# A change to a kernel

A Trainium2 kernel in raw Bass for eight cores. Each change is traced through the code before it is run; then its result is given, and at the end why.

## The reference

~~~python
import jax, jax.numpy as jnp
from jax import lax
import numpy as np
D_MODEL = 2048
BATCH = 8
SEQ = 2048
DEPTH = 4
CHUNK = 64
QBLK = 128
EPS = 1e-6
A_HEADS = 8
A_NOPE = 128
A_ROPE = 64
A_VDIM = 128
A_QLORA = 512
A_KVLORA = 256
ROPE_THETA = 10000.0
B_HEADS = 8
B_HDIM = 128
B_PREV = 8
B_BAND = (B_PREV + 1) * CHUNK
REL_CLIP = 128
SG_WIDTH = D_MODEL
SG_GROUPS = 8
SG_LEN = 128
A_WIDTH = A_HEADS * A_VDIM
B_WIDTH = B_HEADS * B_HDIM
AB_WIDTH = A_WIDTH + B_WIDTH
AB_IN = A_QLORA + A_KVLORA + A_ROPE + 3 * B_WIDTH + AB_WIDTH
N_EVEN = (DEPTH + 1) // 2
N_ODD = DEPTH // 2
kernel_name = "hybrid_mla_bandattn_gmlp_sandwich_adaln"
def rmsnorm(x, g):
    xf = x.astype(jnp.float32)
    y = xf * lax.rsqrt(jnp.mean(xf * xf, axis=-1, keepdims=True) + EPS)
    return y.astype(x.dtype) * g
def layernorm(x, g, b):
    xf = x.astype(jnp.float32)
    mu = jnp.mean(xf, axis=-1, keepdims=True)
    var = jnp.mean(jnp.square(xf - mu), axis=-1, keepdims=True)
    return ((xf - mu) * lax.rsqrt(var + EPS)).astype(x.dtype) * g + b
def rope(x, pos):
    half = x.shape[-1] // 2
    freqs = ROPE_THETA ** (-jnp.arange(half, dtype=jnp.float32) / half)
    ang = pos[:, None] * freqs[None, :]
    cos = jnp.cos(ang)[:, None, :].astype(x.dtype)
    sin = jnp.sin(ang)[:, None, :].astype(x.dtype)
    x1, x2 = x[..., :half], x[..., half:]
    return jnp.concatenate([x1 * cos - x2 * sin, x1 * sin + x2 * cos], axis=-1)
def chunk_causal_attention(q, k, v):
    bsz, s_len, h, dk = q.shape
    nb = s_len // QBLK
    scale = dk ** -0.5
    qb = q.reshape(bsz, nb, QBLK, h, dk).swapaxes(0, 1)
    kchunk = jnp.arange(s_len) // CHUNK
    def one(args):
        qi, i = args
        s = jnp.einsum('bqhd,bkhd->bhqk', qi, k, preferred_element_type=jnp.float32) * scale
        qchunk = (i * QBLK + jnp.arange(QBLK)) // CHUNK
        mask = kchunk[None, :] <= qchunk[:, None]
        p = jax.nn.softmax(jnp.where(mask, s, -jnp.inf), axis=-1)
        return jnp.einsum('bhqk,bkhd->bqhd', p.astype(v.dtype), v)
    o = lax.map(one, (qb, jnp.arange(nb)))
    return o.swapaxes(0, 1).reshape(bsz, s_len, h, v.shape[-1])
def chunk_band_attention(q, k, v, rel_table):
    bsz, s_len, h, d = q.shape
    nc = s_len // CHUNK
    scale = d ** -0.5
    pad = ((0, 0), (B_PREV * CHUNK, 0), (0, 0), (0, 0))
    kp = jnp.pad(k, pad)
    vp = jnp.pad(v, pad)
    rel = (B_PREV * CHUNK + jnp.arange(CHUNK))[:, None] - jnp.arange(B_BAND)[None, :]
    bias = rel_table[:, jnp.clip(rel, -REL_CLIP, REL_CLIP) + REL_CLIP].astype(jnp.float32)
    def one(i):
        qi = lax.dynamic_slice_in_dim(q, i * CHUNK, CHUNK, axis=1)
        kb = lax.dynamic_slice_in_dim(kp, i * CHUNK, B_BAND, axis=1)
        vb = lax.dynamic_slice_in_dim(vp, i * CHUNK, B_BAND, axis=1)
        s = jnp.einsum('bqhd,bkhd->bhqk', qi, kb, preferred_element_type=jnp.float32) * scale + bias[None]
        valid = (i - B_PREV) * CHUNK + jnp.arange(B_BAND) >= 0
        p = jax.nn.softmax(jnp.where(valid[None, None, None, :], s, -jnp.inf), axis=-1)
        return jnp.einsum('bhqk,bkhd->bqhd', p.astype(vb.dtype), vb)
    o = lax.map(one, jnp.arange(nc))
    return o.swapaxes(0, 1).reshape(bsz, s_len, h, d)
def mla_band_mixer(h, w_in, g_q, w_uq, g_kv, w_ukv, rel_table, w_out, pos):
    bsz, s_len, _ = h.shape
    z = h @ w_in
    o1 = A_QLORA
    o2 = o1 + A_KVLORA
    o3 = o2 + A_ROPE
    o4 = o3 + B_WIDTH
    o5 = o4 + B_WIDTH
    o6 = o5 + B_WIDTH
    cq, ckv, kr, bq, bk, bv, gate = jnp.split(z, [o1, o2, o3, o4, o5, o6], axis=-1)
    q = (rmsnorm(cq, g_q) @ w_uq).reshape(bsz, s_len, A_HEADS, A_NOPE + A_ROPE)
    q = jnp.concatenate([q[..., :A_NOPE], rope(q[..., A_NOPE:], pos)], axis=-1)
    kv = (rmsnorm(ckv, g_kv) @ w_ukv).reshape(bsz, s_len, A_HEADS, A_NOPE + A_VDIM)
    kr = rope(kr[:, :, None, :], pos)
    k = jnp.concatenate([kv[..., :A_NOPE], jnp.broadcast_to(kr, (bsz, s_len, A_HEADS, A_ROPE))], axis=-1)
    oa = chunk_causal_attention(q, k, kv[..., A_NOPE:]).reshape(bsz, s_len, A_WIDTH)
    shp = (bsz, s_len, B_HEADS, B_HDIM)
    ob = chunk_band_attention(bq.reshape(shp), bk.reshape(shp), bv.reshape(shp), rel_table)
    ob = ob.reshape(bsz, s_len, B_WIDTH)
    y = jnp.concatenate([oa, ob], axis=-1) * jax.nn.silu(gate)
    return y @ w_out
def spatial_gating_mixer(h, w_in, ln_g, ln_b, w_s, b_s, w_out):
    bsz, s_len, _ = h.shape
    u, v, gate = jnp.split(h @ w_in, 3, axis=-1)
    v = layernorm(v, ln_g, ln_b)
    n = s_len // SG_LEN
    dg = SG_WIDTH // SG_GROUPS
    v = v.reshape(bsz, n, SG_LEN, SG_GROUPS, dg)
    cpos = jnp.arange(SG_LEN) // CHUNK
    mask = cpos[None, :] <= cpos[:, None]
    ws = jnp.where(mask[None], w_s, jnp.zeros((), w_s.dtype))
    sv = jnp.einsum('gij,bnjgd->bnigd', ws, v) + b_s.T[:, :, None]
    y = u * sv.reshape(bsz, s_len, SG_WIDTH) * jax.nn.silu(gate)
    return y @ w_out
def setup_inputs(seed: int = 0) -> dict:
    key = jax.random.key(seed)
    ks = jax.random.split(key, 20)
    f32 = jnp.float32
    nrm = lambda k, shp, s: jax.random.normal(k, shp, f32) * s
    return {
        "x": nrm(ks[0], (BATCH, SEQ, D_MODEL), 1.0),
        "c": nrm(ks[1], (BATCH, D_MODEL), 1.0),
        "w_mod": nrm(ks[2], (DEPTH, D_MODEL, 3 * D_MODEL), 0.5 * D_MODEL ** -0.5),
        "b_mod": nrm(ks[3], (DEPTH, 3 * D_MODEL), 0.01),
        "g_pre": 1.0 + nrm(ks[4], (DEPTH, D_MODEL), 0.05),
        "g_post": 1.0 + nrm(ks[5], (DEPTH, D_MODEL), 0.05),
        "ab_w_in": nrm(ks[6], (N_EVEN, D_MODEL, AB_IN), D_MODEL ** -0.5),
        "a_g_q": 1.0 + nrm(ks[7], (N_EVEN, A_QLORA), 0.05),
        "a_w_uq": nrm(ks[8], (N_EVEN, A_QLORA, A_HEADS * (A_NOPE + A_ROPE)), A_QLORA ** -0.5),
        "a_g_kv": 1.0 + nrm(ks[9], (N_EVEN, A_KVLORA), 0.05),
        "a_w_ukv": nrm(ks[10], (N_EVEN, A_KVLORA, A_HEADS * (A_NOPE + A_VDIM)), A_KVLORA ** -0.5),
        "b_rel_bias": nrm(ks[11], (N_EVEN, B_HEADS, 2 * REL_CLIP + 1), 0.5),
        "ab_w_out": nrm(ks[12], (N_EVEN, AB_WIDTH, D_MODEL), AB_WIDTH ** -0.5),
        "sg_w_in": nrm(ks[13], (N_ODD, D_MODEL, 3 * SG_WIDTH), D_MODEL ** -0.5),
        "sg_ln_g": 1.0 + nrm(ks[14], (N_ODD, SG_WIDTH), 0.05),
        "sg_ln_b": nrm(ks[15], (N_ODD, SG_WIDTH), 0.01),
        "sg_w_s": nrm(ks[16], (N_ODD, SG_GROUPS, SG_LEN, SG_LEN), 0.5 * SG_LEN ** -0.5),
        "sg_b_s": 1.0 + nrm(ks[17], (N_ODD, SG_GROUPS, SG_LEN), 0.05),
        "sg_w_out": nrm(ks[18], (N_ODD, SG_WIDTH, D_MODEL), SG_WIDTH ** -0.5),
    }
def reference(x, c, w_mod, b_mod, g_pre, g_post, ab_w_in, a_g_q, a_w_uq, a_g_kv, a_w_ukv,
              b_rel_bias, ab_w_out, sg_w_in, sg_ln_g, sg_ln_b, sg_w_s, sg_b_s, sg_w_out):
    pos = jnp.arange(x.shape[1], dtype=jnp.float32)
    cs = jax.nn.silu(c)
    for l in range(DEPTH):
        mod = cs @ w_mod[l] + b_mod[l]
        shift, scale, gate = jnp.split(mod[:, None, :], 3, axis=-1)
        h = rmsnorm(x, g_pre[l]) * (1 + scale) + shift
        i = l // 2
        if l % 2 == 0:
            y = mla_band_mixer(h, ab_w_in[i], a_g_q[i], a_w_uq[i], a_g_kv[i], a_w_ukv[i],
                               b_rel_bias[i], ab_w_out[i], pos)
        else:
            y = spatial_gating_mixer(h, sg_w_in[i], sg_ln_g[i], sg_ln_b[i], sg_w_s[i],
                                     sg_b_s[i], sg_w_out[i])
        x = x + gate * rmsnorm(y, g_post[l])
    return x
~~~

## The kernel

This version passes the check below. Parts that the changes do not touch are left out, as marked.

~~~python
import numpy as np
from contextlib import ExitStack
import concourse.bass as bass
import concourse.mybir as mybir
from concourse.bass_utils import run_bass_kernel_spmd
F32 = mybir.dt.float32
BF16 = mybir.dt.bfloat16
AF = mybir.ActivationFunctionType
ALU = mybir.AluOpType
S = 2048
D = 2048
DEPTH = 4
# ... lines 13 to 30 left out
def _merge(d, s):
    for k, v in s.items():
        if d.get(k, 0) < v:
            d[k] = v
class Prog:
# ... lines 36 to 55 left out
    def _publish(self, r, w, wp, key, val):
        for t in r:
            if t.r.get(key, 0) < val:
# ... lines 59 to 65 left out
        for t in wp:
# ... lines 67 to 71 left out
            else:
                if t.w.get(key, 0) < val:
                    t.w[key] = val
    def op(self, eng, fn, r=(), w=(), wp=(), sig=True, dma=False):
# ... lines 76 to 79 left out
        wp = [u for t in wp for u in (t, *t.al)]
        mine = ()
        if eng != "pe":
            xs = [t for t in (*r, *w, *wp) if t.psum]
            if xs:
# ... lines 85 to 88 left out
                for t in xs:
                    for d_ in (t.w, t.r, t.pr):
                        for k, v in d_.items():
                            if k != eng and waits.get(k, 0) < v:
                                waits[k] = v
                own = waits.get(eng)
# ... lines 95 to 114 left out
        elif xs:
            ownv = max([t.ow[1] for t in xs if t.ow[0] == eng], default=0)
            for t in r:
                ownv = max(ownv, t.w.get(eng, 0))
            for t in w:
                if not t.psum:
                    ownv = max(ownv, t.w.get(eng, 0), t.r.get(eng, 0))
            for t in wp:
                ownv = max(ownv, t.r.get(eng, 0))
                if not t.closed:
                    ownv = max(ownv, t.pr.get(eng, 0))
# ... lines 126 to 129 left out
        if dma:
# ... lines 131 to 134 left out
            if self.dval[q][slot] > 0:
                waits[key] = max(waits.get(key, 0), self.dval[q][slot])
# ... lines 137 to 162 left out
    def emit(self, eng, e):
        seen = {}
        for waits, fn, inc in self.stream[eng]:
            for k, v in waits.items():
                if seen.get(k, 0) >= v:
# ... lines 168 to 174 left out
def build(depth=DEPTH):
# ... lines 176 to 210 left out
    with es:
# ... lines 212 to 214 left out
        G = [RG[r][:, 0:32768].rearrange("p (k t) -> p k t", t=2048) for r in range(2)]
# ... lines 216 to 245 left out
        def gt(r, ks, ts_):
            return [GT[r][k][t] for k in ks for t in ts_]
# ... lines 248 to 299 left out
        def dma(q, o, i, r=(), w=(), wp=()):
            P.op(q, lambda e: e.dma_start(out=o, in_=i), r=r, w=w, wp=wp, dma=True)
        def dmaT(o, i, r=(), w=(), wp=()):
            P.op("sp", lambda e: e.dma_start_transpose(out=o, in_=i), r=r, w=w, wp=wp, dma=True)
# ... lines 304 to 318 left out
        def wload(view, src, toks, behind=()):
            dma("pool", view, src.rearrange("(k p) c -> p k c", p=128), r=behind, w=toks)
        def strip_rows(v):
            return v.rearrange("(j c) -> j c", c=512).unsqueeze(1).to_broadcast([4, 32, 512])
        class Mods:
# ... lines 324 to 335 left out
            def load(self):
                if self.nl < len(self.loads) and self.nl < self.nop // self.nkc + len(self.bufs):
                    (l, k), j, kc = self.loads[self.nl]
                    buf, toks = self.bufs[self.nl % len(self.bufs)]
                    c0 = k * 2048 + j * 512
                    wload(buf.rearrange("p (k c) -> p k c", c=512), w_mod[l, kc * 128:(kc + self.nkc) * 128, c0:c0 + 512], toks)
                    self.nl += 1
                    self.at.append(self.clock)
            def op(self):
# ... lines 345 to 354 left out
                buf, toks = self.bufs[n % len(self.bufs)]
                if j == 0 and kc == 8:
                    dma("sp", self.rt, strip_rows(b_mod[l, k * 2048:(k + 1) * 2048]), w=self.rtt)
                w = buf[:, q * 512:(q + 1) * 512]
                sc = ccol_t[:, kc:kc + 1]
                if kc == 0:
                    ts("dve", acc[:], w, sc, None, ALU.mult, None, r=toks + [c_t], w=[acc_t])
                else:
                    stt("dve", acc[:], w, sc, acc[:], ALU.mult, ALU.add, r=toks + [c_t, acc_t], w=[acc_t])
# ... lines 364 to 376 left out
            def fin(self, b):
# ... lines 378 to 385 left out
                if j == 3:
                    if k:
                        dma("sp", acc[:], strip_rows(g_pre[l] if k == 1 else g_post[l]), w=[acc_t])
                    self.row = (l, k, self.clock + (self.lag if k else 0))
            def finish(self):
# ... lines 391 to 399 left out
                dma("sp", MODROW[l, k].rearrange("(j c) -> j c", c=512), rt[0:128:32, :], r=rtt, w=[MR_t[l][k]])
# ... lines 401 to 403 left out
        def consts():
            dma("sp", ccol_t[:], ccol[:, :], wp=[c_t])
            dma("sp", crep_t[:], crep[:, :], wp=[c_t])
# ... lines 407 to 412 left out
        def xbuf(t, hx):
# ... lines 414 to 418 left out
            return G[hx][:, 8 * k:8 * k + 8, 1024:1536].bitcast(F32), gt(hx, range(8 * k, 8 * k + 8), range(8, 12))
# ... lines 420 to 422 left out
        def load_ab(l):
            dma("sp", Rf(A_KB, 8), rep_row(MODROW[l, 1]), r=[MR_t[l][1]], w=RT(A_KB, 8))
            dma("sp", Rf(B_KB, 8), rep_row(MODROW[l, 0]), r=[MR_t[l][0]], w=RT(B_KB, 8))
# ... lines 426 to 430 left out
        def h_shift(x, xt, ht, htt, hr, t):
            tt("dve", b3(ht), x, b3(Rf(B_KB, 8)), ALU.add, r=xt + RT(B_KB, 8), w=htt)
            dmaT(G[hr][:, :, tile(t)], ht, r=htt, w=gt(hr, T16, [t]))
        def load_tile(t, hx, Xcur):
            x, xt = xbuf(t, hx)
            dma("sp", x, b3(Xcur[tile(t), :]), r=[X_t[id(Xcur)][t]], w=xt)
        def boundary(l, yr, ym, wout, corder, Xcur, Xnext, last, begun=None, odd=False, mid=None):
# ... lines 438 to 440 left out
            def chain_a(t):
# ... lines 442 to 446 left out
                act(G[yr][:, :, tile(t)], ps.rearrange("p (k c) -> p k c", c=128), AF.Square, r=pt, w=s_ + gt(yr, T16, [t]), accum=st[:, c:c + 1])
# ... lines 448 to 450 left out
                dma("sp", b3(Xnext[tile(t), :]), x, r=xt, w=[X_t[id(Xnext)][t]])
# ... lines 452 to 456 left out
            def chain_last(t):
# ... lines 458 to 467 left out
                for cg in range(4):
# ... lines 469 to 472 left out
                    dma("sp", b3(Xnext[tile(t), cg * 512:(cg + 1) * 512]), xv, r=xt, wp=[X_t[id(Xnext)][t]])
            if odd:
                loadx(0)
            dma("sp", Rf(0, 8), rep_row(MODROW[l, 2]), r=[MR_t[l][2]], w=RT(0, 8))
            loadx(1)
            for t in range(16):
# ... lines 479 to 481 left out
                for u, cgs in (((0, (0, 1)), (1, (0, 1)), (0, (2, 3))) if t == 0 else ((1, (2, 3)),) if t == 1 else ((t, corder),)) if begun else ((t, corder),):
                    for cg in cgs:
                        for n in range(begun.get(cg, 0) if begun and u == 0 else 0, 16):
# ... lines 485 to 507 left out
        def load_lowrank_rows(i):
            dma("sp", Wf(28, 2), rep_row(a_g_q[i]), w=WT(28, 2))
            dma("sp", Wf(30, 1), rep_row(a_g_kv[i]), w=WT(30, 1))
        def load_lowrank_rest(i):
            wload(Wb(0, 10).rearrange("p (k c) -> p k c", c=320), ab_w_in[i, :, 512:832], WT(0, 10))
            for kc in range(4):
                dma("pool", Wb(12 + kc, 1).rearrange("p (h c) -> p h c", c=64),
                    a_w_uq[i, kc * 128:(kc + 1) * 128, :].rearrange("p (h c) -> p h c", c=192)[:, :, 128:192], w=WT(12 + kc, 1))
        def cq_tile(t, hr, yr, wcq, wcqt, late=None, split=None):
# ... lines 517 to 520 left out
            sgt = gt(yr, [ch], range(4 * q, 4 * q + 4))
            if split is not None:
                sg, sgt = Wb(16 + k, 1), WT(16 + k, 1)
            def one(kc):
                mm(bank(b), G[hr][:, kc, tile(t)], wcq[:, kc, :], kc == 0, kc == 15, r=[GT[hr][kc][t]] + wcqt(kc), w=[PS_t[b]], sig=(kc == 15))
            def put():
                dmaT(G[yr][:, 12:16, tile(t)], sg, r=sgt, w=gt(yr, range(12, 16), [t]))
# ... lines 528 to 542 left out
        def ckv_pass(hr, yr):
            Y = G[yr]
# ... lines 545 to 554 left out
            def ckv(t):
                b = nb()
                for kc in range(16):
                    mm(bank(b)[:, 0:320], G[hr][:, kc, tile(t)], Wb(0, 10)[:, kc * 320:(kc + 1) * 320], kc == 0, kc == 15,
                       r=[GT[hr][kc][t]] + WT(0, 10), w=[PS_t[b]], sig=(kc == 15))
# ... lines 560 to 573 left out
            def qr(t):
# ... lines 575 to 589 left out
                dmaT(Y[:, 4:12, tile(t)], sv, r=svt, w=gt(yr, range(4, 12), [t]))
# ... lines 591 to 593 left out
        def even_layer(i, l, hr, mods, lowrank, wout, first_x):
            yr = 1 - hr
            H, Y = G[hr], G[yr]
# ... lines 597 to 599 left out
            def ldg(n):
                a = 16 + 8 * (n % 2) if n < 8 else 16 + 4 * (n % 2)
                wload(Wb(a, 4).rearrange("p (k c) -> p k c", c=128), w_in[:, 3904 + n * 128:4032 + n * 128], WT(a, 4))
            def ldw(n):
                if n < 8:
                    a = 16 + 8 * (n % 2)
                    wload(Wb(a + 4, 1).rearrange("p (k c) -> p k c", c=128), a_w_uq[i, :, n * 192:n * 192 + 128], WT(a + 4, 1))
                    wload(Wb(a + 5, 1).rearrange("p (k c) -> p k c", c=256), a_w_ukv[i, :, n * 256:(n + 1) * 256], WT(a + 5, 1))
                else:
                    m, p = n - 8, n % 2
                    for a, c0 in ((4 * p, 832), (8 + 4 * p, 1856)):
                        wload(Wb(a, 4).rearrange("p (k c) -> p k c", c=128), w_in[:, c0 + m * 128:c0 + (m + 1) * 128], WT(a, 4))
            def ldv(p):
                wload(Wb(24, 8).rearrange("p (k c) -> p k c", c=256), w_in[:, 2880 + p * 256:2880 + (p + 1) * 256], WT(24, 8))
            def ldtb(m):
                a = 24 + 2 * (m % 2)
                v = Rf(a, 2)[:, 0:384]
                dma("sp", v, tb43[i, m], w=RT(a, 2))
# ... lines 618 to 669 left out
            def rhs_h(kc, tg):
                return H[:, kc, tg * 512:(tg + 1) * 512], gt(hr, [kc], range(4 * tg, 4 * tg + 4))
            def rhs_cq(kc, tg):
                return Y[:, 12 + kc, tg * 512:(tg + 1) * 512], gt(yr, [12 + kc], range(4 * tg, 4 * tg + 4))
            def rhs_ckv(kc, tg):
                return Y[:, 8 + kc, tg * 512:(tg + 1) * 512], gt(yr, [8 + kc], range(4 * tg, 4 * tg + 4))
            def tgs(tg):
                return slice(tg * 512, (tg + 1) * 512)
            def gate_fill(n, tg):
# ... lines 679 to 681 left out
                for j in range(4):
                    for kc in range(16):
                        def f(b, last, t=4 * tg + j, j=j, kc=kc):
                            mm(bank(b)[:, j * 128:(j + 1) * 128], H[:, kc, tile(t)], wv[:, kc, :], kc == 0, kc == 15,
                               r=gt(hr, [kc], [t]) + WT(a, 4), w=[PS_t[b]], sig=last)
                        items.append((f, 0.26))
                def done(b):
# ... lines 689 to 692 left out
                    later.append([3, b, lambda: stt("dve", Y[:, yc[n], tgs(tg)], th, 1.0, bank(b), ALU.add, ALU.mult, r=[PS_t[b]] + tht,
                                                    w=gt(yr, [yc[n]], range(4 * tg, 4 * tg + 4))), (n, tg)])
# ... lines 695 to 700 left out
            def vbuf(n):
                p = n % 2
                if n >= 8 and (n - 8) % 4 < 2:
                    c0 = 14 * 2048 + 2064 * p
                    lin = gt(yr, [14, 15], T16) + [GX_t[yr]]
# ... lines 706 to 728 left out
            def va_fill(n, tg, eng="dve"):
# ... lines 730 to 733 left out
                for j in range(4):
                    for kc in range(2):
                        def f(b, last, j=j, kc=kc):
                            t = 4 * tg + j
                            lv, lt = Y[:, 8 + kc, tile(t)], gt(yr, [8 + kc], [t])
# ... lines 739 to 747 left out
            def vb_fill(p, t2):
                wv = Wb(24, 8).rearrange("p (k c) -> p k c", c=256)
                items = []
                for j in range(2):
                    for kc in range(16):
                        def f(b, last, j=j, kc=kc):
                            t = 2 * t2 + j
                            mm(bank(b)[:, j * 256:(j + 1) * 256], H[:, kc, tile(t)], wv[:, kc, :], kc == 0, kc == 15,
                               r=gt(hr, [kc], [t]) + WT(24, 8), w=[PS_t[b]], sig=last)
# ... lines 757 to 812 left out
            def load_wout(cg):
                wload(H[:, :, tgs(cg)], ab_w_out[i, :, tgs(cg)], gt(hr, T16, range(4 * cg, 4 * cg + 4)))
# ... lines 815 to 817 left out
            MB = Mods(mods[1], 1, [(RG[yr][:, Yb + 512 * k:Yb + 512 * k + 512], gt(yr, [12], range(4 * k, 4 * k + 4))) for k in range(4)],
                      RG[yr][:, Yb + 2048:Yb + 3072], gt(yr, [13], range(8)), RG[yr][:, Yb + 3072:Yb + 4096].bitcast(F32), gt(yr, [13], range(8, 16)), 4)
# ... lines 820 to 844 left out
            def s_stage(x):
# ... lines 846 to 852 left out
                if n < 8:
# ... lines 854 to 856 left out
                    mm(ps, Y[:, kc, tile(kt)], Y[:, rc, qs], False, True, r=gt(yr, [kc], [kt]) + gt(yr, [rc], range(4 * g, 4 * g + 4)), w=[PS_t[b]], sig=True)
# ... lines 858 to 896 left out
            def fin(n, g, pr):
# ... lines 898 to 912 left out
                if (n, g) in half:
                    dmaT(Y[:, yc[n], tgs(g)].rearrange("p (t d) -> p t d", d=128), sv, r=svt, w=gt(yr, [yc[n]], range(4 * g, 4 * g + 4)))
# ... lines 915 to 1004 left out
        def wv_load(i, cg, behind=()):
            a = 16 * (cg % 2)
            wload(Wb(a, 16).rearrange("p (k c) -> p k c", c=512), sg_w_in[i, :, 2048 + cg * 512:2048 + (cg + 1) * 512], WT(a, 16), behind)
        def odd_layer(i, l, hr, mods, next_wcq):
            yr = 1 - hr
            H, Y = G[hr], G[yr]
# ... lines 1011 to 1031 left out
            def setup(part):
# ... lines 1033 to 1041 left out
                dma("sp", lng, lng_col[:, i * 16:(i + 1) * 16], w=lt)
                dma("sp", lnb, lnb_col[:, i * 16:(i + 1) * 16], wp=lt)
                dma("pool", raw, sg_w_s[i].rearrange("g i j -> i g j"), w=rawt)
                dma("sp", bsr, rep_row(sg_b_s[i]), w=bsrt)
# ... lines 1046 to 1055 left out
            def v_tile(cg, t):
# ... lines 1057 to 1059 left out
                for kc in range(16):
                    mm(bank(b), H[:, kc, tile(t)], wv[:, kc, :], kc == 0, kc == 15, r=gt(hr, [kc], [t]) + WT(a, 16), w=[PS_t[b]], sig=(kc == 15))
                s_, stt_ = tmpb()
                act(s_, bank(b), AF.Copy, r=[PS_t[b]], w=stt_)
                dma("sp", VR[tile(t), cg * 512:(cg + 1) * 512], s_, r=stt_, wp=[VR_t[t]])
# ... lines 1065 to 1075 left out
            def v_load(t):
                a = 8 + 8 * (t % 2)
                dma("sp", Rf(a, 8), VR[tile(t), :], r=[VR_t[t]], w=RT(a, 8))
# ... lines 1079 to 1084 left out
            def mix(t):
                va = 24 + 4 * (t % 2)
                for q in range(4):
# ... lines 1088 to 1095 left out
                    for fc in fcs:
                        j = fc - 4 * q
                        src = bank(b)[:, j * 128:(j + 1) * 128]
                        if fc in late:
                            if tmp is None:
                                tmp, tmt = tmpb()
                            stt("dve", tmp[:, j * 128:(j + 1) * 128], src, lng[:, fc:fc + 1], E[:, fc, :], ALU.mult, ALU.add,
                                r=[PS_t[b]] + lt + Et, wp=tmt)
                        else:
                            stt("dve", Y[:, fc, tile(t)], src, lng[:, fc:fc + 1], E[:, fc, :], ALU.mult, ALU.add,
                                r=[PS_t[b]] + lt + Et, w=gt(yr, [fc], [t]))
                    if late:
                        j0, j1 = late[0] - 4 * q, late[-1] - 4 * q + 1
                        yv = Y[:, 4 * q + j0:4 * q + j1, tile(t)]
                        yt = gt(yr, late, [t])
# ... lines 1111 to 1115 left out
            def pair_load(pr):
                u, ut, g, gtt = pair_views(pr)
                wload(u, w_in[:, pr * 256:(pr + 1) * 256], ut)
                wload(g, w_in[:, 4096 + pr * 256:4096 + (pr + 1) * 256], gtt)
            def unit(fc, tg):
# ... lines 1121 to 1125 left out
                for b, wv, wt in ((bg, g, gtt), (bu, u, ut)):
                    for kc in range(16):
                        mm(bank(b), wv[:, kc, cs], H[:, kc, rs], kc == 0, kc == 15, r=gt(hr, [kc], range(4 * tg, 4 * tg + 4)) + wt, w=[PS_t[b]], sig=(kc == 15))
# ... lines 1129 to 1132 left out
                if nd:
                    yv = Y[:, fc, tg * 512:tg * 512 + nd * 128]
                    yt = gt(yr, [fc], range(4 * tg, 4 * tg + nd))
                    tt("pool", sg[:, 0:nd * 128], sg[:, 0:nd * 128], yv, ALU.mult, r=sgt + yt, w=sgt)
                tt("dve", Y[:, fc, rs], bank(bu), sg, ALU.mult, r=[PS_t[bu]] + sgt, w=gt(yr, [fc], ts_))
# ... lines 1138 to 1173 left out
            for p in range(12):
                steps = 16 if p < 4 else 8
                for s in range(steps):
                    if (p, s) == (3, 8):
                        tk["v"] = False
                    if p < 11 and s == (1 if p > 3 else 5 if p == 3 else 3):
                        next_weights(p)
                    if p < 4:
                        v_tile(p, s)
                        if (p, s) in SETUP:
                            setup(SETUP.index((p, s)))
                        if p == 3:
                            if s == 2:
                                v_load(0)
                                v_load(1)
                            if s >= 9 and s % 2 == 1:
                                v_norm((s - 9) // 2)
                                v_load((s - 9) // 2 + 2)
                                if s >= 11:
                                    mix((s - 11) // 2)
                                    state["mix"] += 1
                    else:
                        pr = p - 4
                        pump(p, s, True)
                        if p == 9 and s == 7:
                            wload(Rb(24, 16).rearrange("p (k c) -> p k c", c=512), sg_w_out[i, :, 1024:1536], RT(24, 16))
                        if pr < 7:
                            unit(2 * pr + s // 4, s % 4)
                        else:
                            unit(2 * pr + s % 2, s // 2)
                            if s == 0:
                                wload(Wb(0, 16).rearrange("p (k c) -> p k c", c=512), sg_w_out[i, :, 1536:2048], WT(0, 16))
                            if s % 2 == 1:
                                tg = s // 2
                                if tg < 2:
                                    wload(H[:, :, tg * 512:(tg + 1) * 512], sg_w_out[i, :, tg * 512:(tg + 1) * 512], gt(hr, T16, range(4 * tg, 4 * tg + 4)))
                                elif tg == 3 and next_wcq is not None:
                                    next_wcq(hr)
                        if state["mix"] < 16:
                            t = state["mix"]
                            if t + 1 < 16:
                                v_norm(t + 1)
                                if t + 3 < 16:
                                    v_load(t + 3)
                            mix(t)
                            state["mix"] += 1
                    pump(p, s)
                if p == 2:
                    if M.pend is not None:
                        M.fin(nb())
                    M.clock += M.lag
                    M.finish()
                    assert M.nop == M.nkc * M.nl
            assert not M.left(), M.left()
        def startup():
            hr, yr = 0, 1
            H = G[hr]
            consts()
            ident = Rf(0, 1)[:, 0:128]
            dma("sp", ident, ident_in[:, :], w=RT(0, 1))
            mc = Rf(1, 1)[:, 0:48]
            dma("sp", mc, mcol[:, :], w=RT(1, 1))
            csc = Rb(2, 1)[:, 0:16]
            cp("dve", csc, ccol_t[:], r=[c_t], w=RT(2, 1))
            xs = {}
            for t in range(16):
                if 8 <= t < 10:
                    c = 8 * (t - 8)
                    xs[t] = (H[:, c:c + 8, 1536:2048].bitcast(F32), gt(hr, range(c, c + 8), range(12, 16)))
                elif 10 <= t < 12:
                    a = 8 * (t - 9)
                    xs[t] = (b3(Rf(a, 8)), RT(a, 8))
                else:
                    k = (6, 7)[t] if t < 2 else t - 2 if t < 8 else t - 12
                    xs[t] = (b3(RG[yr][:, k * 4096:(k + 1) * 4096].bitcast(F32)), gt(yr, [2 * k, 2 * k + 1], T16))
            NF = 6
            A, B = ab_t[:, 0:16], ab_t[:, 16:32]
            WCQ = Rb(28, 16).rearrange("p (k c) -> p k c", c=512)
            junk, jt = Rb(4, 4), RT(4, 4)
            mq = [(0, 8, third, 4 * h, 4) for third in (1, 0) for h in range(4)]
# ... lines 1254 to 1278 stand in the diff
                if r0 + nr == 16:
                    o = (A if third else B)[:, c:c + nc_]
                    tt("dve", o, bank(7)[:, c0:c0 + nc_], mc[:, c0:c0 + nc_], ALU.add, r=[PS_t[7]] + RT(1, 1), wp=[ab_tok[third]])
                    if third:
                        stt("dve", o, o, 1.0, mc[:, 32 + c:32 + c + nc_], ALU.add, ALU.mult, r=[ab_tok[1]] + RT(1, 1), w=[ab_tok[1]])
            def loadx(t, after=()):
                x, xt = xs[t]
                dma("sp", x, b3(x_in[tile(t), :]), r=[X_t[id(x_in)][t]] + list(after), w=xt)
            def scale(t):
                x, xt = xs[t]
                c, s_ = newst()
                act(b3(junk), x, AF.Square, r=xt, w=s_ + jt, accum=st[:, c:c + 1])
                rs = rstd_of(c, s_, D)
                ts("dve", x, x, rs, None, ALU.mult, None, r=xt + s_, w=xt)
            ev = {"k": 0, "banks": (6, 7)}
            def turn(p, j):
                b = ev["banks"][ev["k"] % len(ev["banks"])]
                for q in range(2):
                    kc = 2 * j + q
                    for i in range(2):
                        x, xt = xs[2 * p + i]
                        o = bank(b)[:, (2 * q + i) * 128:(2 * q + i + 1) * 128]
                        src = x[:, kc // 2, (kc % 2) * 128:(kc % 2 + 1) * 128]
                        P.op("pe", lambda e, o=o, src=src: e.transpose(o, src, ident), r=xt + RT(0, 1), w=[PS_t[b]], sig=(q == 1 and i == 1))
                for q in range(2):
                    kc = 2 * j + q
                    o = H[:, kc, p * 256:(p + 1) * 256]
                    i_ = bank(b)[:, q * 256:(q + 1) * 256]
                    w = gt(hr, [kc], [2 * p, 2 * p + 1])
                    if ev["k"] % 2:
                        act(o, i_, AF.Identity, r=[PS_t[b]] + ab_tok, w=w, bias=B[:, kc:kc + 1], scale=A[:, kc:kc + 1])
                    else:
                        ts("dve", o, i_, A[:, kc:kc + 1], B[:, kc:kc + 1], ALU.mult, ALU.add, r=[PS_t[b]] + ab_tok, w=w)
                ev["k"] += 1
            def cq(t, b):
                return cq_tile(t, hr, yr, WCQ, lambda kc: RT(28 + kc, 1), split=b)
            for k in range(8):
                mod_load(k)
                if k == 5:
                    wload(WCQ, ab_w_in[0, :, 0:512], RT(28, 16))
            for t in range(NF):
                loadx(t)
            load_lowrank_rows(0)
            for t in range(NF):
                scale(t)
            first = [cq(t, t) for t in range(NF)]
            for k0, k1, j0, j1 in ((0, 8, 0, 4), (8, 12, 4, 6), (12, 16, 6, 8)):
                for k in range(k0, k1):
                    cols(k)
                    if k + 8 < 16:
                        mod_load(k + 8)
                    if k in (12, 13):
                        loadx(k - 2)
                for j in range(j0, j1):
                    for p in range(NF // 2):
                        turn(p, j)
                        if j > j0 and j1 < 8:
                            for t in (2 * p, 2 * p + 1):
                                for _ in range(2):
                                    first[t][0].pop(0)()
                if j1 == 8:
                    scale(6)
                    scale(7)
                for t in range(NF):
                    while len(first[t][0]) > 16 - 2 * j1:
                        first[t][0].pop(0)()
                    if j1 == 8:
                        first[t][1]()
                if k1 == 12:
                    loadx(6, mbuf(14)[1][:1])
                    loadx(7, mbuf(15)[1][:1])
                    loadx(8)
                    loadx(9)
            ev.update(k=0, banks=range(6))
            for p in range(3, 9):
                c0 = cq(2 * p - 2, 6) if p > 3 else None
                c1 = cq(2 * p - 1, 7) if p > 3 else None
                for j in range(8):
                    if p < 8:
                        turn(p, j)
                    k = {0: 0, 1: 1}.get(j) if p == 3 else {2: 0, 4: 1}.get(j)
                    if k is not None and 2 * p + 2 + k < 16:
                        scale(2 * p + 2 + k)
                    if p > 3:
                        c = c0 if j < 4 else c1
                        for _ in range(4):
                            c[0].pop(0)()
                        if not c[0]:
                            c[1]()
                if p < 5:
                    loadx(2 * p + 6)
                    loadx(2 * p + 7)
                if p == 5:
                    load_lowrank_rest(0)
            dma("sp", Rf(0, 4), ropec[:, :], w=RT(0, 4))
            dma("sp", Rf(4, 4), ropes[:, :], w=RT(4, 4))
        def whole():
            startup()
            Xcur = x_in
            hr = 0
            for l in range(depth):
                yr = 1 - hr
                i = l // 2
                last = l + 1 == depth
                Xnext = out if last else XS[(l + 1) % 2]
                if l % 2 == 0:
                    mods = ([(l, 2)] + ([] if last else [(l + 1, 1)]), [] if last else [(l + 1, 0)])
                    if l:
                        late = []
                        rr["bank"] = 0
                        for t in range(16):
                            cq_tile(t, hr, yr, G[yr][:, :, 1536:2048], lambda kc: gt(yr, [kc], range(12, 16)), late)
                        for f in late:
                            f()
                        dma("sp", Rf(0, 4), ropec[:, :], w=RT(0, 4))
                        dma("sp", Rf(4, 4), ropes[:, :], w=RT(4, 4))
                    def wo(cg, n):
                        return G[hr][:, n, cg * 512:(cg + 1) * 512], gt(hr, [n], range(4 * cg, 4 * cg + 4))
                    begun = even_layer(i, l, hr, mods, lambda: ckv_pass(hr, yr), wo, lambda: load_tile(0, None, Xcur))
                    boundary(l, yr, YC, wo, (0, 1, 2, 3), Xcur, Xnext, last, begun, mid=None if last else lambda: wv_load(i, 0, [X_t[id(Xnext)][1]]))
                else:
                    mods = [(l, 2)] + ([] if last else [(l + 1, 1), (l + 1, 0)])
                    nw = None
                    if not last:
                        def nw(r):
                            wload(G[r][:, :, 1536:2048], ab_w_in[i + 1, :, 0:512], gt(r, T16, range(12, 16)))
                    odd_layer(i, l, hr, mods, nw)
                    if not last:
                        load_lowrank_rows(i + 1)
                    def wo(cg, n):
                        if cg < 2:
                            return G[hr][:, n, cg * 512:(cg + 1) * 512], gt(hr, [n], range(4 * cg, 4 * cg + 4))
                        if cg == 2:
                            return Rb(24 + n, 1), RT(24 + n, 1)
# ... lines 1413 to 1416 left out
                hr = yr
# ... lines 1418 to 1498 left out
~~~

## The check

Each version is built for the chip and then run in the instruction-level simulator with its race detector on. The run must end, and the outputs must be finite and agree with the reference within bounds. A version can fail by a data race, a semaphore race, a deadlock, NaN or inf, wrong values, a read of memory that it has not written, or a refusal by the build. The simulator fills memory that was never written with NaN and refuses most reads of bytes that still belong to an earlier tile. The race detector takes semaphore waits and drains, with what follows from them, as order. Queue order serves between TensorE's matmuls and transposes, except in the row-tile case below; on another engine it does not order a compute instruction's write after an earlier compute instruction's read, whatever the distance. It also counts as data races, when nothing orders them, two engines on one PSUM bank and 32-partition quadrant, reads included; two matmuls from different row tiles of one tiling mode into one bank and quadrant; and two Pool instructions in which different Q7 cores both read or both write the same 16 partitions, the cores being counted from each operand's start partition. A wait on an engine's compute instruction covers its earlier compute instructions. Most reads of SBUF or PSUM bytes last written under another tensor's name are refused, padding included.

## Change 1, to the kernel above

~~~diff
--- before.py
+++ after.py
@@ -1254,25 +1254,24 @@
             mq += [(c, 4, third, 8 * h, 8) for c in (8, 12) for third in (1, 0) for h in range(2)]
             def mbuf(k):
                 j = k % 8
+                if k < 4:
+                    return H[:, 4 * j:4 * j + 4, 1024:2048], gt(hr, range(4 * j, 4 * j + 4), range(8, 16))
                 if j < 4:
-                    return H[:, 4 * j:4 * j + 4, 1024:2048], gt(hr, range(4 * j, 4 * j + 4), range(8, 16))
+                    c, q = 8 * (j % 2), 2 + j // 2
+                    return H[:, c:c + 8, q * 512:(q + 1) * 512], gt(hr, range(c, c + 8), range(4 * q, 4 * q + 4))
                 v, toks = (Rb(8 * (j - 3), 8), RT(8 * (j - 3), 8)) if j < 6 else (Wb(8 * (j - 6), 8), WT(8 * (j - 6), 8))
-                return v.rearrange("p (k c) -> p k c", c=1024), toks
+                return v.rearrange("p (k c) -> p k c", c=1024 if k < 8 else 512), toks
             def mod_load(k):
                 c, nc_, third, r0, nr = mq[k]
                 buf, toks = mbuf(k)
                 src = w_mod[0, r0 * 128:(r0 + nr) * 128, third * 2048 + c * 128:third * 2048 + (c + nc_) * 128]
-                if nr == 4:
-                    wload(buf, src, toks)
-                else:
-                    for q in range(2):
-                        dma("pool", buf[:, :, q * 512:(q + 1) * 512], src[q * 512:(q + 1) * 512].rearrange("(k p) c -> p k c", p=128), **{"wp" if q else "w": toks})
+                wload(buf, src, toks)
             def cols(k):
                 c, nc_, third, r0, nr = mq[k]
                 buf, toks = mbuf(k)
                 c0 = 16 * (1 - third) + c
                 for q in range(nr):
-                    v = buf[:, q, :] if nr == 4 else buf[:, q % 4, (q // 4) * 512:(q // 4 + 1) * 512]
+                    v = buf[:, q, :]
                     for m in range(nc_):
                         mm(bank(7)[:, c0 + m:c0 + m + 1], v[:, m * 128:(m + 1) * 128], csc[:, r0 + q:r0 + q + 1], r0 + q == 0 and m == 0,
                            r0 + q == 15, r=toks + RT(2, 1), w=[PS_t[7]], sig=(q == nr - 1 and m == nc_ - 1), skip=True)
~~~

### Trace

1. The hunk in order:
   - `mbuf(k)` for `k < 4` keeps `H[:, 4j:4j+4, 1024:2048]`.
   - For `k` 8 to 11 it now returns `H[:, c:c+8, q*512:(q+1)*512]`, with `c = 8*(j%2)`, `q = 2+j//2` and tokens `range(4q, 4q+4)`.
   - For `j >= 4`, the `Rb`/`Wb` views are cut at 1024 columns for `k < 8` and at 512 for `k >= 8`.
   - `mod_load` makes one `wload` in place of two half DMAs for `nr == 8`.
   - `cols` reads `buf[:, q, :]` in all cases. Bank 7, its columns and its flags are unchanged.

2. Shapes. `mq` holds 16 entries. Numbers 0 to 7 are `(0, 8, third, 4*h, 4)`: four row chunks by 1024 columns. Numbers 8 to 15 are `(c, 4, third, 8*h, 8)`: eight row chunks by 512 columns.
   - For k = 8, `src` is `w_mod[0, 0:1024, 3072:3584]`, which `wload` rearranges to [128, 8, 512]. The new view `H[:, 0:8, 1024:1536]` is [128, 8, 512], so the shapes agree.
   - For k = 12, `Rb(8, 8)` holds 8 × 512 bf16 elements, the unit seen in `WCQ = Rb(28, 16)` with `c=512`. Cut at 512 it is 8 by 512, which agrees. For k = 4 it is 4 by 1024, as before.
   - Each is a plain load from the Pool queue of the kind the kernel uses elsewhere, such as `wload(H[:, :, tgs(cg)], ...)`. The innermost run is contiguous.

3. Reads in `cols`. For k = 8, `v = buf[:, q, :]` with q from 0 to 7 pairs with `csc[:, r0 + q]`. The load puts row chunk `r0 + q` at index q, so the pairing is right. For k < 8 nothing changes. Inside one buffer the new layout is consistent.

4. Which bytes each H buffer covers (chunk index × columns), and the tokens:

   | k | chunks | columns | token times |
   |---|---|---|---|
   | 0 | 0–3 | 1024–2047 | 8–15 |
   | 1 | 4–7 | 1024–2047 | 8–15 |
   | 2 | 8–11 | 1024–2047 | 8–15 |
   | 3 | 12–15 | 1024–2047 | 8–15 |
   | 8 | 0–7 | 1024–1535 | 8–11 |
   | 9 | 8–15 | 1024–1535 | 8–11 |
   | 10 | 0–7 | 1536–2047 | 12–15 |
   | 11 | 8–15 | 1536–2047 | 12–15 |

   In the old code buffer k+8 covered exactly buffer k. Now buffer 8 covers half of buffer 0 and half of buffer 1.

5. Question: is each old buffer fully consumed before a new load lands on it? The loop says `cols(k)`, then `if k + 8 < 16: mod_load(k + 8)`, for k from 0 to 7.
   - First trip, k = 0: `cols(0)` reads buffer 0, then `mod_load(8)` is issued. It writes chunks 0–7, columns 1024–1535. Chunks 4–7 there are the left half of buffer 1.
   - Second trip, k = 1: only now does `cols(1)` read `H[:, 4:8, 1024:2048]`. Its left 512 columns now belong to load 8.
   - Nothing re-issues load 1, since `mod_load(0..7)` ran before the loop. Buffer 1's left half is lost before its only reader.

6. The other trips.
   - After `cols(1)`, `mod_load(9)` writes chunks 8–15, columns 1024–1535, which is the left half of buffers 2 and 3, both unread. `cols(2)` and `cols(3)` then read it.
   - After `cols(2)`, `mod_load(10)` writes chunks 0–7, columns 1536–2047; buffers 0 and 1 have been read by then.
   - After `cols(3)`, `mod_load(11)` writes chunks 8–15, columns 1536–2047; buffers 2 and 3 have been read.
   - From k = 4 on, buffers k and k+8 again coincide. `cols(7)` with `mod_load(15)` shares `Wb(8, 8)`, read before it is overwritten.

7. Is the overwrite a race or an ordered one? `mod_load(8)` goes through `wload` with `w=toks`, and its tokens include `GT[hr][4..7][8..11]`. `cols(1)` reads with `r=toks + RT(2, 1)`, and its tokens include the same ones. Its matmuls come later in program order, so on this bookkeeping they depend on load 8's completion. The Trainium skill's DMA page says that once the full semaphore increment has arrived the data has landed. Load 8 as a writer is likewise tracked against the earlier load 1 and the reads of `cols(0)`. Parts of `op` are left out, but the tokens name both sides exactly, so the printed lines make this an ordered read of the wrong data.

8. Deadlock question: `mod_load(8)` needs only `cols(0)` and earlier loads. `cols(1)` needs load 8, and `mod_load(9)` needs `cols(1)`. The chain runs forward in program order and has no cycle.

9. What values result? `cols(1)` is entry `(0, 8, 1, 4, 4)`: scale columns 0–7 (128 features each), rows 4–7. Load 8 is `(8, 4, 1, 0, 8)`: its chunks 4–7 hold rows 4–7 of scale feature chunks 8–11. So for m = 0 to 3, `cols(1)` multiplies the right rows of the wrong features. `cols(2)` and `cols(3)` get rows 8–15 of feature chunks 8–11 from load 9, for m = 0 to 3. The data are finite weights, so there is neither NaN nor unwritten memory.

10. Size of the error. Scale for features 0–511 of layer 0 keeps its proper terms from rows 0–3 only; 12 of 16 row chunks come from features 1024–1535. Weights have deviation 0.5·2048^-0.5, so scale itself is some tenths, and the error is of that same size. It goes into `A` through `stt("dve", o, o, 1.0, mc..., ALU.add, ALU.mult)` and multiplies a quarter of `h` for every token. Both the attention inputs and the gate of layer 0 change by many percent. The exact bound of the check is not printed, but this is far above bf16 rounding.

11. Remaining places.
    - `turn` for p = 0 to 2 writes H columns 0–767 only, away from these buffers.
    - `loadx(8)` and `loadx(9)` write H columns 1536–2047 after the 8–11 group, so after `cols(10)` and `cols(11)`; the tokens 12–15 are shared.
    - `loadx(10)` and `loadx(11)` follow `cols(12)` and `cols(13)` on `Rf(8, 8)` and `Rf(16, 8)`.
    - `mbuf(14)[1][:1]` and `mbuf(15)[1][:1]` still give one `WT` token each, since only the view's shape changed.
    - `turn` for p = 4 and later writes H from column 1024 on, long after the last `cols`.
    - Bank 7's start flag, `r0 + q == 0 and m == 0`, and its columns are untouched.

12. Weighing. The overwrite of buffers 1, 2 and 3 before `cols(1)`, `cols(2)` and `cols(3)` is fixed by program order, so it holds on every schedule. The tokens order both sides, which speaks against a race, and the data are finite. The forecast is finite outputs that disagree with the reference; the remaining doubt is whether the bound is loose enough to hide a changed quarter of layer 0's scale.

Verdict before the run: it gives wrong values (chance of passing: 4 in 100).

### Result

The version gave wrong values.

~~~text
output 0 (8, 2048, 2048): relative error 5.932e-02 (under 2e-2 is asked for); farthest at (7, 109, 303): -0.8154375553131104 for -2.0605640411376953
~~~

## Trying a fix

Steps 5 and 6 found it: `mod_load(8)` and `mod_load(9)` overwrite the unread buffers of `cols(1)`, `cols(2)` and `cols(3)`. Step 10's finite error fits 5.932e-02 against 2e-2. Each new H load must wait until both buffers it straddles are read; pairing the loads supplies that.

~~~diff
--- before.py
+++ after.py
@@ -1258,5 +1258,5 @@
                     return H[:, 4 * j:4 * j + 4, 1024:2048], gt(hr, range(4 * j, 4 * j + 4), range(8, 16))
                 if j < 4:
-                    c, q = 8 * (j % 2), 2 + j // 2
+                    c, q = 8 * (j // 2), 2 + j % 2
                     return H[:, c:c + 8, q * 512:(q + 1) * 512], gt(hr, range(c, c + 8), range(4 * q, 4 * q + 4))
                 v, toks = (Rb(8 * (j - 3), 8), RT(8 * (j - 3), 8)) if j < 6 else (Wb(8 * (j - 6), 8), WT(8 * (j - 6), 8))
@@ -1325,5 +1325,7 @@
                 for k in range(k0, k1):
                     cols(k)
-                    if k + 8 < 16:
+                    if k < 8 and (k > 3 or k % 2):
+                        if k < 4:
+                            mod_load(k + 7)
                         mod_load(k + 8)
                     if k in (12, 13):
~~~

Loads 8 and 9 now cover chunks 0–7 and are issued after `cols(1)`; loads 10 and 11 cover chunks 8–15 after `cols(3)`. Loads 12 to 15 stay as they were. All sixteen loads are issued once, in order, and the single `wload` remains. `loadx(8)` and `loadx(9)` still follow `cols(11)` and name the shared tokens. The dependencies run forward only, so a deadlock is unlikely; left-out lines of `op` leave a small doubt. Chance of passing: 94 in 100.

The patched version passed the check.

The run confirms the patched order of loads; the patched version was not run on a chip. It cures the fault: each of loads 8 to 11 now follows the readers of both buffers it straddles. Loads 8 and 10 are each issued one `cols` later than in the failing version, and the single `wload` stays. The remapping in `mbuf` and the new issue order were run together, so neither hunk is proven alone.

## Why change 1 failed

The rule comes from the code: a buffer may be reloaded only after its last reader has been issued. Before the change `mbuf(k)` and `mbuf(k + 8)` covered the same bytes, so `cols(k)` followed by `mod_load(k + 8)` was enough. On a chip the shared tokens would likewise place the wrong load ahead of its reader, so the wrong bytes would be read there too (not run).

The trace in hindsight. Steps 5 and 6 decided it. Recounted, the coverage table, the `mq` entries and the 12 of 16 row chunks hold. One link in step 8 is false: `mod_load(9)` does not need `cols(1)`, since its tokens are chunks 8–15 and those of `cols(1)` are chunks 4–7, `RT(2, 1)` and `PS_t[7]`; the step's conclusion, no cycle, stands. Step 7 rests partly on left-out parts of `op` for its claim that the overwrite is ordered; the result, wrong values with no race reported, agrees. It also settles the doubt left in step 12: 5.932e-02 exceeds the 2e-2 bound. The trace named no second fault, and the run of the patched version showed none.

To carry over. When a change gives a later load a buffer of another shape over earlier ones, list which earlier buffers its bytes cover and check that each of their readers is issued before that load. Dependency tokens order the accesses in program order, so they do not bring back overwritten data.
